# A change to a kernel

A Trainium2 kernel in Tile for eight cores. Each change is traced through the code before it is run; then its result is given, and at the end why.

## The inputs

From the reference program:

~~~python
D_MODEL = 2048
BATCH = 1
SEQ = 256
DEPTH = 1
GRID_W = 64
CTX_LEN = 256
MIX_WIDTH = D_MODEL
ATT_WIDTH = MIX_WIDTH // 2
RWKV_WIDTH = MIX_WIDTH - ATT_WIDTH
ATT_HEAD_DIM = 128
N_Q_HEADS = ATT_WIDTH // ATT_HEAD_DIM
N_KV_HEADS = 2
GQA_GROUP = N_Q_HEADS // N_KV_HEADS
KV_WIDTH = N_KV_HEADS * ATT_HEAD_DIM
WINDOW = 128
BLOCK = 128
ROPE_BASE = 10000.0
RWKV_HEAD_DIM = 64
N_RWKV_HEADS = RWKV_WIDTH // RWKV_HEAD_DIM
LORA_W = 64
LORA_A = 64
LORA_G = 128
N_DIR = 2
ATT_IN = ATT_WIDTH + 2 * KV_WIDTH
RWKV_IN = 3 * RWKV_WIDTH + N_DIR * (LORA_W + LORA_A) + LORA_G
IN_WIDTH = ATT_IN + RWKV_IN
D_FF = 4 * D_MODEL
N_MOD = 6
NORM_EPS = 1e-6
GN_EPS = 64e-5
kernel_name = 'hybrid_swa_rwkv7_diffusion_block'
_drawn_inputs = setup_float32
def setup_float32(seed: int = 0) -> dict:
    key = jax.random.key(0)
    ks = jax.random.split(key, 32)
    L, D, R = DEPTH, D_MODEL, RWKV_WIDTH
    f32 = jnp.float32
    def nrm(k, shape, scale):
        return jax.random.normal(k, shape, f32) * scale
    def gain(k, shape):
        return 1.0 + nrm(k, shape, 0.02)
    return {
        'x': nrm(ks[0], (BATCH, SEQ, D), 1.0),
        'c': nrm(ks[1], (BATCH, D), 1.0),
        'ctx': nrm(ks[2], (BATCH, CTX_LEN, D), 1.0),
        'c_ctx': nrm(ks[3], (D,), 1.0),
        'w_ada': nrm(ks[4], (L, D, N_MOD * D), D ** -0.5),
        'b_ada': nrm(ks[5], (L, N_MOD * D), 0.01),
        'g_pre_mix': gain(ks[6], (L, D)),
        'g_post_mix': gain(ks[7], (L, D)),
        'g_pre_mlp': gain(ks[8], (L, D)),
        'g_post_mlp': gain(ks[9], (L, D)),
        'w_in': nrm(ks[10], (L, D, IN_WIDTH), D ** -0.5),
        'attn_sink': nrm(ks[11], (L, N_Q_HEADS), 0.5),
        'rwkv_mu_prev': jax.random.uniform(ks[12], (L, RWKV_IN), f32, 0.0, 0.5),
        'rwkv_mu_next': jax.random.uniform(ks[13], (L, RWKV_IN), f32, 0.0, 0.5),
        'rwkv_w0': nrm(ks[14], (L, N_DIR, R), 0.5),
        'rwkv_w2': nrm(ks[15], (L, N_DIR, LORA_W, R), 0.5 * LORA_W ** -0.5),
        'rwkv_a0': nrm(ks[16], (L, N_DIR, R), 0.5),
        'rwkv_a2': nrm(ks[17], (L, N_DIR, LORA_A, R), 0.5 * LORA_A ** -0.5),
        'rwkv_g2': nrm(ks[18], (L, LORA_G, R), LORA_G ** -0.5),
        'rwkv_k_k': 0.85 + nrm(ks[19], (L, R), 0.05),
        'rwkv_k_a': 1.0 + nrm(ks[20], (L, R), 0.05),
        'rwkv_r_k': nrm(ks[21], (L, N_RWKV_HEADS, RWKV_HEAD_DIM), 0.1),
        'rwkv_ln_w': gain(ks[22], (L, R)),
        'rwkv_ln_b': nrm(ks[23], (L, R), 0.01),
        'w_out': nrm(ks[24], (L, D, D), D ** -0.5),
        'w_mlp_in': nrm(ks[25], (L, D, D_FF), D ** -0.5),
        'w_mlp_out': nrm(ks[26], (L, D_FF, D), D_FF ** -0.5),
    }
def setup_float32(seed=0):
    import zlib
    import numpy as np
    out = dict(_drawn_inputs(seed))
    spreads = {}
    factors = {'b_ada': 3.135,
     'g_pre_mix': 3.761,
     'g_post_mix': 4.946,
     'g_pre_mlp': 19.216,
     'g_post_mlp': 60.556,
     'attn_sink': 8.0,
     'rwkv_ln_w': 113.61,
     'rwkv_ln_b': 200.0,
     'rwkv_k_k': 4.992}
    for name, (base, spread) in spreads.items():
        noise = np.random.default_rng([zlib.crc32(name.encode()), seed]).standard_normal(out[name].shape)
        drawn = base * np.exp(spread * noise) if base else spread * noise
        out[name] = jnp.asarray(drawn.astype(out[name].dtype))
    for name, factor in factors.items():
        out[name] = (out[name] * factor).astype(out[name].dtype)
    return out
def setup_inputs():
    return {k: jnp.asarray(v).astype(jnp.bfloat16) for k, v in setup_float32(0).items()}
~~~

## The kernel

This version passes the check below. Parts that the changes do not touch are left out, as marked.

~~~python
import numpy as np
import ml_dtypes
from concourse import mybir
import concourse.bass as bass
from contextlib import ExitStack
A = mybir.AluOpType
F = mybir.ActivationFunctionType
BF = mybir.dt.bfloat16
FP = mybir.dt.float32
G8 = [list(range(8))]
LORA_SLOTS = [
    ("w", 0, 0, 0, 48, 0), ("w", 0, 1, 0, 16, 48),
    ("w", 1, 1, 16, 32, 0), ("w", 1, 2, 0, 32, 32),
    ("a", 0, 2, 32, 16, 0), ("a", 0, 3, 0, 48, 16),
    ("a", 1, 4, 0, 48, 0), ("a", 1, 5, 0, 16, 48),
    ("g", 0, 5, 16, 32, 0), ("g", 0, 6, 0, 48, 32), ("g", 0, 7, 0, 48, 80),
]
def input_shard_spec():
    return {}
def _consts():
    ident = np.eye(128, dtype=np.float32)
    t = np.arange(64)
    row, col = t[:, None], t[None, :]
    two = lambda m: np.concatenate([m, m], 0).astype(np.float32)
    kq = np.arange(128)
    parts = {"ident": ident, "bo": np.kron(np.eye(2), np.ones((64, 64))), "i64": two(np.eye(64)),
             "cen": np.kron(np.eye(2), np.eye(64) - 1.0 / 64)}
    parts["st0"], parts["st1"] = two(col > row), two(col < row)
    parts["in0"], parts["in1"] = two(col >= row), two(col <= row)
    for d in range(2):
        for lev in range(6):
            b = 2 << lev
            same = (row // b) == (col // b)
            rhalf, chalf = (row % b) >= b // 2, (col % b) >= b // 2
            m = same & ((rhalf & ~chalf) if d == 0 else (~rhalf & chalf))
            parts["l%d%d" % (d, lev)] = two(m | (row == col))
    parts["ones"] = np.ones((128, 128))
    parts["am0"] = np.where(kq[None, :] <= kq[:, None], 0.0, -1e30)
    parts["am1"] = np.where(kq[None, :] >= kq[:, None], 0.0, -1e30)
    inv = 10000.0 ** (-np.arange(32, dtype=np.float32) / 32)
    tok = np.arange(256)
# ... lines 42 to 60 left out
def kernel(tc, ins, outs):
    nc = tc.nc
    V, S, G, PE, SP = nc.vector, nc.scalar, nc.gpsimd, nc.tensor, nc.sync
    out = outs[0]
    ds = bass.ds
    X_ = mybir.AxisListType.X
# ... lines 67 to 72 left out
    def psum(shape, dt=FP, p=None):
        return (p or pp).tile(shape, dt, name="pb", tag="pb")
    def fps(shape, dt=FP):
        return psum(shape, dt, pf)
    def tl(shape, dt, name, p=None, tag=None):
        return (p or phase[0]).tile(shape, dt, name=name, tag=tag or name)
    SQ = float(np.sqrt(2048.0))
    streams = [0]
    class exchange:
        def __init__(self, outs_, n):
            streams[0] += 1
            self.es = ExitStack()
            self.cc = self.es.enter_context(tc.collective(replica_groups=G8, shared_outs=outs_, sems=n, stream="s%d" % streams[0]))
            self.sems = list(self.cc.sems)
        def send(self, dst, src, pattern, key="repeat"):
            sem = self.sems.pop(0)
            self.cc.remote_dma_broadcast_einops(dst, src, remote_sem=sem, **{key: pattern})
            self.cc.wait_inc(sem, 16, acquire=[dst])
        def close(self):
            self.es.close()
    def bcast(dst, src, pattern, key="repeat"):
        x = exchange([dst], 1)
        x.send(dst, src, pattern, key)
        x.close()
# ... lines 97 to 101 left out
    def C(k):
        o, n = coff[k]
        return cst[:, o:o + n]
# ... lines 105 to 113 left out
    S.dma_start(cst[:, 0:256], ctab[:, 0:256])
    S.preload_act_table_set("natural_log_exp_and_others")
    sp_pid = nc.sync.partition_id()
    g_pid = nc.gpsimd.partition_id()
# ... lines 118 to 123 left out
    KCH = ((0, 4), (4, 8), (8, 12), (12, 14), (14, 16))
# ... lines 125 to 138 left out
    def load_in(w, b, o_, n, c0=0):
        SP.dma_start(wb(w, b)[:, :, c0:c0 + n], winb[:, b, :, ds(sp_pid * n + o_, n)])
# ... lines 141 to 144 left out
    for i, n in enumerate(("rwkv_ln_w", "rwkv_ln_b")):
        SP.dma_start(rowsL[61 + i:62 + i, :], mys(ins[n]))
    SP.dma_start(sinkb[:], ins["attn_sink"][:, ds(sp_pid, 1)].to_broadcast([128, 1]))
    def load_lora(i0, i1):
        for i in range(i0, i1):
            kind, d, R, r0, n, l0 = LORA_SLOTS[i]
            if kind == "g":
                src = ins["rwkv_g2"][0, l0:l0 + n]
            else:
                src = ins["rwkv_w2" if kind == "w" else "rwkv_a2"][0, d, l0:l0 + n]
            SP.dma_start(wl[64 + r0:64 + r0 + n, i, :], src[:, ds(sp_pid * 128, 128)])
    epsn = tl([128, 4], FP, "epsn", pool)
    V.memset(epsn[:, 0:1], 1e-6)
    V.memset(epsn[:, 1:2], 64e-5)
    V.memset(epsn[:, 2:3], 20.0 * float(np.log(2.0)))
    V.memset(epsn[:, 3:4], float(2.0 ** -60))
    pE = fps([128, 64], BF)
    PE.transpose(pE[:], rowsE[:], C("ident")[0:64, 0:64])
    prmE = tl([128, 64], FP, "prmE", pool)
    V.tensor_copy(prmE[:], pE[:])
    e_ = tl([128, 32], FP, "e_", pool)
    S.activation(e_[:], prmE[:, 0:32], F.Exp, scale=-1.0)
    V.tensor_scalar(e_[:], e_[:], 1.0, None, A.add)
    V.reciprocal(e_[:], e_[:])
    sil = tl([128, 2, 16], BF, "sil", pool)
# ... lines 170 to 195 left out
    rst = tl([128, 4], FP, "rst", pool)
    V.tensor_reduce(rst[:], ssall[:].rearrange("p r t -> p t r"), axis=X_, op=A.add)
    S.activation(rst[:], rst[:], F.Ln, scale=1.0 / 2048, bias=epsn[:, 0:1])
    S.activation(rst[:], rst[:], F.Exp, scale=-0.5)
    xn = tl([128, 4, 256], BF, "xn", poolA)
    pxT = [psum([128, 2, 256], BF) for _ in range(2)]
    def tokens_t():
        for tt in range(4):
            V.tensor_scalar(xn[:, tt, :], xb[:, tt, :], rst[:, tt:tt + 1], None, A.mult)
            for b in range(2):
                PE.transpose(pxT[tt // 2][:, b, tt % 2 * 128:tt % 2 * 128 + 128], xn[:, tt, b * 128:b * 128 + 128], C("ident"))
    NW = 11
    pm = fps([128, 4, 2])
    for k0, k1 in KCH:
        for sb in range(4):
            for k in range(k0, k1):
                PE.matmul(pm[:, sb, :], wa1[:, k, sb // 2, (sb % 2) * 128:(sb % 2) * 128 + 128],
                          sil[:, :, k], start=(k == 0 and sb == 0), stop=(k == 15 and sb == 3), skip_group_check=True)
        if k1 == 8:
            tokens_t()
# ... lines 216 to 218 left out
    m1 = tl([128, 4, 2], FP, "m1", pool)
    V.tensor_tensor(m1[:], pm[:], prmE[:, 34:38].unsqueeze(2).to_broadcast([128, 4, 2]), A.add)
    gs = tl([128, 2, 2], FP, "gs", pool)
    V.scalar_tensor_tensor(gs[:], m1[:, 2:4, :], 1.0, prmE[:, 32:34].unsqueeze(2).to_broadcast([128, 2, 2]), A.add, A.mult)
    for b in range(2):
        for cx in range(2):
            sl = slice(cx * 256, cx * 256 + 256)
            a1, a2 = gs[:, b, 1 - cx:2 - cx], m1[:, b, 1 - cx:2 - cx]
            if cx == 0:
                V.tensor_scalar(hS[b][:, sl], pxT[cx][:, b, :], a1, a2, A.mult, A.add)
            else:
                S.activation(hS[b][:, sl], pxT[cx][:, b, :], F.Identity, scale=a1, bias=a2)
    for b in range(2):
        xh.send(hall[b][:], hS[b][:], "R p f -> S p R f")
    xh.close()
    allA = tl([112, 8, 512], BF, "allA")
    xa = exchange([allA[64:112], allA[0:64]], 2)
    pL = fps([128, 128], BF)
    PE.transpose(pL[:], rowsL[:], C("ident"))
# ... lines 238 to 246 left out
    load_lora(4, 8)
    col = lambda i, n=1: prm[:, i:i + n]
    KK, KA, RK, LNW, LNB = 58, 59, 60, 61, 62
    negm = tl([128, 4], FP, "negm")
    mcol = {"A": (64, 65), "k": (49, 52), "v": (50, 53), "r": (48, 51)}
    dg = {}
    for i, (nme, (p_, n_)) in enumerate(mcol.items()):
        V.tensor_tensor(negm[:, i:i + 1], col(p_), col(n_), A.add)
        V.tensor_scalar(negm[:, i:i + 1], negm[:, i:i + 1], -1.0, 1.0, A.mult, A.add)
        d_ = tl([128, 3, 128], BF, "dg" + nme)
        for j, sc in enumerate((col(p_), negm[:, i:i + 1], col(n_))):
            V.tensor_scalar(d_[:, j, :], C("ident"), sc, None, A.mult)
        dg[nme] = d_
    def project(w, m, x_only, pool_=None):
        N = 256 if x_only else 512
        ks = list(range(16))
        ps = []
        def go(n=16):
            if not ps:
                ps.append(psum([m, N], FP, pool_))
            p = ps[0]
            for k in ks[:n]:
                b, R = k // 8, k % 8
                PE.matmul(p[:], w[:, 2 * R + b, :], hall[b][:, R, 512 - N:512], start=(k == 0), stop=(k == 15))
            del ks[:n]
            return p
        return go
    def shift_in(p, m, x_only, nme, eng):
        nb = 1 if x_only else 2
        buf = tl([m, nb, 258], BF, "sh" + nme, tag="sh" + ("kA" if nme in "kA" else "vr"))
        G.memset(buf[:, :, 0:1], 0.0)
        G.memset(buf[:, :, 257:258], 0.0)
        src = p[:].rearrange("p (b t) -> p b t", b=nb)
        if eng is S:
            S.copy(buf[:, :, 1:257], src)
        else:
            V.tensor_copy(buf[:, :, 1:257], src)
        return buf
    def shift_mm(buf, m, x_only, nme, pool_=None):
        qs = []
        for h in range(1 if x_only else 2):
            q = psum([m, 256], FP, pool_)
            for j in range(3):
                PE.matmul(q[:], dg[nme][0:m, j, 0:m], buf[:, h, j:j + 256], start=(j == 0), stop=(j == 2))
            qs.append(q)
        return qs
    S.preload_act_table_set("exp_and_others")
    doA, doK = project(wA, 112, False), project(wK, 128, False)
    doA(8)
    doK(3)
    pA = doA()
    bufA = shift_in(pA, 112, False, "A", S)
    doK(3)
    sA = shift_mm(bufA, 112, False, "A")
    pK = doK()
    srcA = tl([112, 512], BF, "srcA")
    for h in range(2):
        V.tensor_copy(srcA[64:112, 256 * h:256 * h + 256], sA[h][64:112])
    xa.send(allA[64:112], srcA[64:112], "R p f -> S p R f")
    for h in range(2):
        S.copy(srcA[0:64, 256 * h:256 * h + 256], sA[h][0:64])
    xa.send(allA[0:64], srcA[0:64], "R p f -> S p R f")
    xa.close()
    V.tensor_copy(wV[0:1, 0, 0:1], srcA[0:1, 0:1])
    for b in range(2):
        load_in(wV, b, 3584, 128)
    for b in range(2):
        load_in(wQ, b, 0, 128)
    cmid = coff["ones"][0]
    SP.dma_start(cst[:, 256:cmid], ctab[:, 256:cmid])
    load_lora(8, 11)
    SP.dma_start(cst[:, cmid:], ctab[:, cmid:])
    w1 = tl([128, 16, 1024], BF, "w1", pool)
    w1v = ins["w_mlp_in"][0].rearrange("(k p) n -> p k n", p=128)
    def load_w1(k0, k1):
        for kc in range(k0, k1):
            SP.dma_start(w1[:, 4 * kc:4 * kc + 4, :], w1v[:, 4 * kc:4 * kc + 4, ds(sp_pid * 1024, 1024)])
    load_w1(0, 2)
    hb = tl([128, 6], FP, "hb")
    V.tensor_scalar(hb[:, 0:4], col(54, 4), 0.5, None, A.mult)
    V.tensor_scalar(hb[:, 4:5], col(KA), 0.5, None, A.mult)
    V.tensor_scalar(hb[:, 5:6], col(KA), -0.5, 1.0, A.mult, A.add)
    smask = tl([128, 8, 65], BF, "smask")
    G.memset(smask[:], 1.0)
    G.memset(smask[:, :, 0:1], 0.0)
    CDEC = -0.5 * float(np.exp(-0.5))
    ch = lambda t: t.rearrange("p (c t) -> p c t", t=64)
    thL = tl([112, 3, 512], BF, "thL")
    lxs = []
    for d in range(2):
        lx = tl([128, 8, 65], FP, "lx%d" % d)
        G.memset(lx[:, :, 0:1], 0.0)
        lxs.append(lx)
    st = [{}, {}]
    def lora_mm(src, i0):
        p = psum([128, 512])
        for j in range(2):
            PE.matmul(p[:], wl[64:112, i0 + j, :], src[64:112, LORA_SLOTS[i0 + j][2], :], start=(j == 0), stop=(j == 1))
        return p
    doR, doV = project(wR, 128, True), project(wV, 128, False, pf)
    bufK = shift_in(pK, 128, False, "k", V)
    doR(4)
    S.activation(thL[64:112, 0:2], allA[64:112, 0:2, :], F.Tanh)
    S.activation(thL[64:112, 2:3], allA[64:112, 2:3, :], F.Tanh)
    pws, pas = [], []
    for d in range(2):
        pws.append(lora_mm(thL, 2 * d))
        pas.append(lora_mm(allA, 4 + 2 * d))
    sK = shift_mm(bufK, 128, False, "k")
    pRr = doR()
    for d in range(2):
        q = st[d]
        S.activation(lxs[d][:, :, 1:65], ch(pws[d][:]), F.Tanh, scale=0.5, bias=hb[:, d:d + 1])
        q["tha"] = tl([128, 512], BF, "tha%d" % d)
        S.activation(q["tha"][:], pas[d][:], F.Tanh, scale=0.5, bias=hb[:, 2 + d:3 + d])
    sg = tl([112, 3, 256], BF, "sg")
    S.activation(sg[64:112], allA[64:112, 5:8, 256:512], F.Tanh, scale=0.5)
    S.preload_act_table_set("natural_log_exp_and_others")
    kbf = tl([128, 512], BF, "kbf")
    kkf = tl([128, 512], BF, "kkf", tag="Y0")
    sq = tl([128, 512], BF, "sq", tag="Y1")
    lnk = tl([128, 512], FP, "lnk", tag="rot")
    rk = tl([128, 512], BF, "rk", tag="T0_0")
    kk = tl([128, 512], BF, "kk")
    rbf = tl([128, 256], BF, "rbf")
    def scan(d):
        q = st[d]
        lx = lxs[d]
        V.tensor_scalar(lx[:, :, 1:65], lx[:, :, 1:65], CDEC, CDEC, A.mult, A.add)
        P = q["P"] = tl([128, 8, 65], FP, "P%d" % d)
        V.tensor_tensor_scan(P[:].rearrange("p c t -> p (c t)"), smask[:].rearrange("p c t -> p (c t)"),
                             lx[:].rearrange("p c t -> p (c t)"), 0.0, A.mult, A.add)
        q["am"] = tl([128, 512], BF, "am%d" % d)
        G.tensor_scalar(q["am"][:], q["tha"][:], -0.5, -0.5, A.mult, A.add)
        q["kf"] = tl([128, 512], BF, "kf%d" % d)
        G.tensor_scalar(q["kf"][:], q["tha"][:], hb[:, 4:5], hb[:, 5:6], A.mult, A.add)
    scan(0)
    for h in range(2):
        V.tensor_scalar(kkf[:, 256 * h:256 * h + 256], sK[h][:], col(KK), None, A.mult)
    V.tensor_tensor(sq[:], kkf[:], kkf[:], A.mult)
    pss = psum([128, 512])
    PE.matmul(pss[:], C("bo"), sq[:], start=True, stop=True)
    S.activation(lnk[:], pss[:], F.Ln, scale=float(2.0 ** 40), bias=epsn[:, 3:4])
    S.activation(rk[:], lnk[:], F.Exp, scale=-0.5, bias=epsn[:, 2:3])
    bufR = shift_in(pRr, 128, True, "r", V)
    doV(4)
    sR = shift_mm(bufR, 128, True, "r")[0]
    doV(6)
    scan(1)
    V.scalar_tensor_tensor(kk[:], rk[:], 1e12, kkf[:], A.min, A.mult)
    def exps(d):
        q = st[d]
        P = q["P"]
        ea = q["ea"] = tl([128, 512], BF, "ea%d" % d)
        eb = q["eb"] = tl([128, 512], BF, "eb%d" % d)
        lo, hi = P[:, :, 0:64], P[:, :, 1:65]
        S.activation(ch(ea[:]), lo if d == 0 else hi, F.Exp, scale=1.0 if d == 0 else -1.0)
        S.activation(ch(eb[:]), hi if d == 0 else lo, F.Exp, scale=-1.0 if d == 0 else 1.0)
    def stream(d):
        q = st[d]
        ar = q["ar"] = tl([128, 2, 8, 64], BF, "ar%d" % d)
        bt = q["bt"] = tl([128, 512], BF, "bt%d" % d)
        V.tensor_tensor(ar[:, 0], ch(kk[:]), ch(q["ea"][:]), A.mult)
        V.tensor_tensor(bt[:], kk[:], q["am"][:], A.mult)
        V.tensor_tensor(ar[:, 1, 4:8, :], ch(rbf[:]), ch(q["er"][:]), A.mult)
        V.tensor_tensor(bt[:], bt[:], q["eb"][:], A.mult)
    def stream_k(d):
        q = st[d]
        E = G if d else V
        kd = q["kd"] = tl([128, 512], BF, "kd%d" % d)
        kt = q["kt"] = tl([128, 512], BF, "kt%d" % d)
        E.tensor_tensor(kd[:], kbf[:], q["kf"][:], A.mult)
        E.tensor_tensor(kt[:], kd[:], q["eb"][:], A.mult)
    def exps_r(d):
        q = st[d]
        P = q["P"]
        q["er"] = tl([128, 256], BF, "er%d" % d)
        S.activation(ch(q["er"][:]), P[:, 4:8, 1:65] if d == 0 else P[:, 4:8, 0:64], F.Exp, scale=1.0 if d == 0 else -1.0)
    for d in range(2):
        exps(d)
        exps_r(d)
    for d in range(2):
        st[d]["D"] = tl([128, 8], FP, "D%d" % d)
        S.activation(st[d]["D"][:].unsqueeze(2), st[d]["P"][:, :, 64:65], F.Exp)
    G.tensor_scalar(sg[64:112], sg[64:112], 0.5, 0.5, A.mult, A.add)
    vbf = tl([128, 512], BF, "vbf")
    def v_shift():
        bufV = shift_in(doV(), 128, False, "v", S)
        yield
        sV = shift_mm(bufV, 128, False, "v", pf)
        for h in range(2):
            S.copy(vbf[:, 256 * h:256 * h + 256], sV[h][:])
        yield
    qk = tl([64, 2, 2, 256], BF, "qk")
    doQ = project(wQ, 128, True, pf)
    def q_evac():
        pQ = doQ()
        for hf in range(2):
            S.activation(qk[:, hf, 0, :], pQ[64 * hf:64 * hf + 64, :], F.Copy, scale=float(128.0 ** -0.5))
    HS = (slice(0, 64), slice(64, 128))
    i64b = tl([128, 8, 64], BF, "i64b")
    G.tensor_copy(i64b[:], C("i64").unsqueeze(1).to_broadcast([128, 8, 64]))
    def bc(k, n):
        return C(k).unsqueeze(1).to_broadcast([128, n, 64])
    def units(lo=0):
        for cc in range(lo // 2, 4):
            for h in range(2):
                for e in range(2):
                    yield cc, h, e, 2 * cc + h, 2 * cc + e
    def tokmajor(src, dst, eng):
        p = psum([128, 4, 128], BF)
        for cc in range(4):
            PE.transpose(p[:, cc, :], src(cc), C("ident"))
        pv = p[:].rearrange("p c (h x) -> p (c h) x", h=2)
        if eng is V:
            V.tensor_copy(dst, pv)
        else:
            S.copy(dst, pv)
    def scores(d, lhs):
        q = st[d]
        ps = [psum([128, 4, 2, 64]) for h in range(2)]
        for cc, h, e, u, c in units():
            lh = q[lhs][HS[h], 64 * c:64 * c + 64]
            n = 1 if c < 4 else 2
            PE.matmul(ps[h][HS[e], cc, 0:n, :], lh, q["ar"][HS[h], 0:n, c, :], start=True, stop=True)
        return ps
    def hv(t, h):
        return t.rearrange("p (c h) t -> p c h t", h=2)[:, :, h, :]
    def bd(p, lhs, rhs):
        for u in range(8):
            for e in range(2):
                PE.matmul(p[HS[e], u, :], lhs[HS[e], u, :], rhs[HS[e], u, :], start=True, stop=True)
    def prod(lhs, rhs):
        p = psum([128, 8, 64])
        bd(p, lhs, rhs)
        return p
    def t64(name, d, tag=None):
        return tl([128, 8, 64], BF, "%s%d" % (name, d), tag=tag and tag + str(d))
    def inv_mask(d, ps):
        q = st[d]
        q["BR"] = tl([128, 8, 2, 64], BF, "BR%d" % d)
        AI = q["AI"] = t64("AI", d)
        for h in range(2):
            V.tensor_tensor(hv(AI[:], h), ps[h][:, :, 0, :], bc("st%d" % d, 4), A.mult)
    def inv_diag(d):
        AI = st[d]["AI"]
        V.tensor_tensor(AI[:], AI[:], i64b[:], A.add)
        for e in range(2):
            G.tensor_copy(AID[d][HS[e], :, 64 * e:64 * e + 64], AI[HS[e]])
    def br_mask(d, ps):
        for h in range(2):
            V.tensor_tensor(hv(st[d]["BR"][:, 4:8, 1, :], h), ps[h][:, 2:4, 1, :], bc("in%d" % d, 2), A.mult)
    def inv_turn(d):
        q = st[d]
        p = psum([128, 8, 64])
        for u in range(8):
            for e in range(2):
                PE.matmul(p[HS[e], u, :], q["AI"][HS[e], u, :], C("i64")[HS[e], :], start=True, stop=True)
        return p
    def inv_first(d, p):
        q = st[d]
        T = q["T"] = t64("T0_", d, "T0_")
        V.tensor_tensor(T[:], p[:], bc("l%d0" % d, 8), A.mult)
    def inv_first_t(d):
        q = st[d]
        TT = q["TT"] = t64("TT0_", d)
        V.tensor_tensor(TT[:], q["AI"][:], bc("l%d0" % (1 - d), 8), A.mult)
    def inv_x(d, lev):
        q = st[d]
        if lev == 1:
            p = prod(q["AI"], q["T"])
        else:
            p = psum([128, 8, 64])
            for u in range(8):
                PE.matmul(p[:, u, :], AID[d][:, u, 0:128], q["T"][:, u, :], start=True, stop=True)
        q["Y"] = t64("Y", d, "Y")
        V.tensor_tensor(q["Y"][:], p[:], bc("l%d%d" % (d, lev), 8), A.mult)
    def inv_t(d, lev):
        q = st[d]
        if lev < 5:
            p1 = prod(q["TT"], q["Y"])
            q["T"] = t64("T%d_" % (lev % 2), d, "T%d_" % (lev % 2))
            S.copy(q["T"][:], p1[:])
        p2 = prod(q["Y"], q["TT"])
        q["TT"] = t64("TT%d_" % (lev % 2), d)
        if d == 1 and lev % 2:
            V.tensor_copy(q["TT"][:], p2[:])
        else:
            S.copy(q["TT"][:], p2[:])
    def k_scores(d):
        q = st[d]
        q["KR"] = tl([128, 8, 2, 64], BF, "KR%d" % d)
        ps = scores(d, "kt")
        for h in range(2):
            V.tensor_tensor(hv(q["KR"][:, :, 0, :], h), ps[h][:, :, 0, :], bc("st%d" % d, 4), A.mult)
            V.tensor_tensor(hv(q["KR"][:, 4:8, 1, :], h), ps[h][:, 2:4, 1, :], bc("in%d" % d, 2), A.mult)
    def lv(d):
        q = st[d]
        p = psum([128, 8, 64])
        for u in range(8):
            for e in range(2):
                PE.matmul(p[HS[e], u, :], q["KR"][HS[e], u, 0, :], vt[HS[e], u, :], start=True, stop=True)
        S.copy(q["al"][:, :, 1, :], p[:])
    def tok_a(d):
        q = st[d]
        q["al"] = tl([128, 8, 2, 64], BF, "al%d" % d)
        tokmajor(lambda cc: q["ar"][:, 0, 2 * cc:2 * cc + 2, :].rearrange("p c t -> p (c t)"), q["al"][:, :, 0, :], S)
    def tok_b(d, eng=S):
        tokmajor(lambda cc: st[d]["bt"][:, 128 * cc:128 * cc + 128], st[d]["BR"][:, :, 0, :], eng)
    def tok_k(d, eng=S):
        st[d]["ktk"] = t64("ktk", d)
        tokmajor(lambda cc: st[d]["kt"][:, 128 * cc:128 * cc + 128], st[d]["ktk"][:], eng)
    vt = tl([128, 8, 64], BF, "vt")
    def tok_v():
        p = psum([128, 4, 128])
        for cc in range(4):
            PE.matmul(p[:, cc, :], vbf[:, 128 * cc:128 * cc + 128], C("cen"), start=True, stop=True)
        S.copy(vt[:], p[:].rearrange("p c (h x) -> p (c h) x", h=2))
    kr = tl([64, 2, 512], BF, "kr")
    vr = tl([64, 2, 512], BF, "vr")
    rot = tl([64, 2, 2, 256], BF, "rot")
    qkr = tl([64, 2, 2, 256], BF, "qkr")
    vtok = tl([128, 4, 128], BF, "vtok")
    attT = tl([128, 256], BF, "attT", pool)
    sinkf = tl([128, 1], FP, "sinkf")
    PT = tl([128, 4, 256], BF, "PT", tag="rot")
    cosb = C("cos").rearrange("p (h t) -> p h t", h=2)
    sinb = C("sin").rearrange("p (h t) -> p h t", h=2)
    def att_kv():
        kv2 = nc.s_assert_within((g_pid >> 2) * 2, 0, 2, skip_runtime_bounds_check_because="the core index is below 8")
        G.tensor_copy(kr[:], allA[0:64, ds(kv2, 2), :])
        G.tensor_copy(qk[:, :, 1, :], kr[:, :, 256:512])
        G.tensor_tensor(qkr[:, :, 1, :], qk[:, :, 1, :], cosb[0:64], A.mult)
        G.tensor_copy(vr[:], allA[0:64, ds(kv2 + 4, 2), :])
    def att_rot(z):
        for a_, b_ in ((0, 32), (32, 0)):
            (G if z else V).tensor_tensor(rot[b_:b_ + 32, :, z, :], qk[a_:a_ + 32, :, z, :], sinb[a_:a_ + 32], A.mult)
        if z == 0:
            G.tensor_tensor(qkr[:, :, z, :], qk[:, :, z, :], cosb[0:64], A.mult)
        G.tensor_tensor(qkr[:, :, z, :], qkr[:, :, z, :], rot[:, :, z, :], A.add)
    def att_v():
        V.tensor_copy(sinkf[:], sinkb[:])
        pvt = fps([128, 4, 2, 64], BF)
        for blk in range(4):
            for hf in range(2):
                PE.transpose(pvt[:, blk, hf, :], vr[:, hf, 128 * blk:128 * blk + 128], C("ident")[0:64, 0:64])
        S.copy(vtok[:], pvt[:].rearrange("p b h t -> p b (h t)"))
    Prs = {}
    def att_s(qt):
        psc = fps([128, 512])
        for hf in range(2):
            lq = qkr[:, hf, 0, 128 * qt:128 * qt + 128]
            PE.matmul(psc[:, 0:256], lq, kr[:, hf, 0:256], start=(hf == 0), stop=False, skip_group_check=True)
            PE.matmul(psc[:, 256:512], lq, qkr[:, hf, 1, :], start=False, stop=False, skip_group_check=True)
        mo = 256 + 128 * (1 - qt)
        PE.matmul(psc[:, mo:mo + 128], C("ident"), C("am%d" % qt), start=False, stop=True, skip_group_check=True)
        mx = tl([128, 4], FP, "mx%d" % qt)
        V.tensor_reduce(mx[:, 0:1], psc[:], axis=X_, op=A.max)
        V.tensor_scalar(mx[:, 0:1], mx[:, 0:1], sinkf[:], -1.0, A.max, A.mult)
        Prs[qt] = (tl([128, 512], BF, "Pr%d" % qt, tag="vr" if qt == 0 else "Pr1"), mx, psc)
    def att_e(qt):
        Pr, mx, psc = Prs[qt]
        S.activation(Pr[:], psc[:], F.Exp, bias=mx[:, 0:1], accum_out=mx[:, 1:2])
        S.activation(mx[:, 2:3], sinkf[:], F.Exp, bias=mx[:, 0:1])
    def att_n(qt):
        Pr, mx, psc = Prs[qt]
        V.tensor_tensor(mx[:, 1:2], mx[:, 1:2], mx[:, 2:3], A.add)
        V.reciprocal(mx[:, 3:4], mx[:, 1:2])
        V.tensor_scalar(Pr[:], Pr[:], mx[:, 3:4], None, A.mult)
    def att_t(qt):
        ppt = psum([128, 4, 128], BF)
        for blk in range(4):
            PE.transpose(ppt[:, blk, :], Prs[qt][0][:, 128 * blk:128 * blk + 128], C("ident"))
        S.copy(PT[:, :, 128 * qt:128 * qt + 128], ppt[:])
    def att_o():
        pat = psum([128, 256])
        for blk in range(4):
            PE.matmul(pat[:], vtok[:, blk, :], PT[:, blk, :], start=(blk == 0), stop=(blk == 3))
        S.copy(attT[:], pat[:])
    gate = tl([128, 256], BF, "gate")
    bon = tl([128, 256], BF, "bon")
    rr = tl([128, 256], BF, "rr")
    bv = tl([128, 256], FP, "bv")
    gw = tl([128, 256], FP, "gw")
    def gate_():
        pg = fps([128, 256])
        for j in range(3):
            PE.matmul(pg[:], wl[64:112, 8 + j, :], sg[64:112, j, :], start=(j == 0), stop=(j == 2))
        S.copy(gate[:], pg[:])
        G.tensor_tensor(bon[:], st[0]["kd"][:, 256:512], st[1]["kd"][:, 256:512], A.add)
        G.tensor_scalar(rr[:], rbf[:], col(RK), 0.5, A.mult, A.mult)
        G.tensor_tensor(bon[:], bon[:], rr[:], A.mult)
    def bonus():
        pbn = fps([128, 256])
        PE.matmul(pbn[:], C("bo"), bon[:], start=True, stop=True)
        V.tensor_tensor(bv[:], pbn[:], vbf[:, 256:512], A.mult)
        G.tensor_scalar(bv[:], bv[:], col(LNB), None, A.add)
        G.tensor_tensor(bv[:], bv[:], gate[:], A.mult)
        G.tensor_scalar(gw[:], gate[:], col(LNW), None, A.mult)
    xmT = tl([128, 2, 16, 16], BF, "xmT", pool)
    def x_mine():
        pxm = psum([128, 16, 32], BF)
        for k in range(16):
            PE.transpose(pxm[:, k, :], xm[:, 128 * k:128 * k + 128], C("ident")[0:32, 0:32])
        S.copy(xmT[:].rearrange("p a k t -> p k a t"), pxm[:].rearrange("p k (a t) -> p k a t", a=2))
    wo = wa2 = poolB = xm = None
    def q_pass_and_loads():
        nonlocal wo, wa2, poolB, xm
        q_evac()
        esA.close()
        poolB = es.enter_context(tc.sbuf_pool(name="phB", bufs=1, side="left", reuse_waits="tile"))
        wo = tl([128, 2, 2048], BF, "wo", poolB)
        wa2 = tl([128, 16, 4, 256], BF, "wa2", poolB)
        for s_ in range(4):
            SP.dma_start(wa2[:, :, s_, :], wada[:, :, 2 + s_, ds(sp_pid * 256, 256)])
        xm = tl([32, 2048], BF, "xm", poolB)
        for a in range(2):
            SP.dma_start(xm[16 * a:16 * a + 16, :], ins["x"][0, ds(sp_pid * 16 + a * 128, 16), :])
        for i in range(2):
            SP.dma_start(wo[:, i, :], ins["w_out"][0, ds(sp_pid * 128 + i * 1024, 128), :])
        load_w1(2, 4)
    AID = [tl([128, 8, 192], BF, "AID0", tag="thL"), tl([128, 8, 128], BF, "AID1")]
    for d in range(2):
        G.memset(AID[d][:], 0.0)
    vs = v_shift()
    V.tensor_copy(rbf[:], sR[:])
    stream(0)
    for h in range(2):
        S.copy(kbf[:, 256 * h:256 * h + 256], sK[h][:])
    doV(6)
    ps0 = scores(0, "bt")
    next(vs)
    doQ(6)
    stream(1)
    ps1 = scores(1, "bt")
    doQ(6)
    inv_mask(0, ps0)
    inv_mask(1, ps1)
    inv_diag(0)
    inv_diag(1)
    q_pass_and_loads()
    pt0 = inv_turn(0)
    br_mask(0, ps0)
    inv_first(0, pt0)
    pt1 = inv_turn(1)
    next(vs)
    inv_first(1, pt1)
    inv_first_t(0)
    inv_first_t(1)
    br_mask(1, ps1)
    att_kv()
    one = lambda f, *a: (lambda: f(*a))
    pm2 = []
    mm2 = [(sb, k) for sb in range(8) for k in range(16)]
    def mods2(n):
        if not pm2:
            pm2.append(fps([128, 8]))
        for sb, k in mm2[:n]:
            PE.matmul(pm2[0][:, sb:sb + 1], wa2[:, k, sb // 2, (sb % 2) * 128:(sb % 2) * 128 + 128],
                      sil[:, 0, k:k + 1], start=(k == 0), stop=(k == 15))
        del mm2[:n]
    steps = [
        [one(stream_k, 0), one(tok_v)],
        [one(tok_a, 0), one(stream_k, 1)],
        [one(k_scores, 0)],
        [one(att_rot, 1), one(att_rot, 0), one(att_v)],
        [one(k_scores, 1)],
        [one(tok_a, 1), one(lv, 0)],
        [],
        [one(lv, 1), one(gate_), one(tok_k, 0, V), one(tok_b, 0, V)],
        [],
        [one(tok_b, 1), one(tok_k, 1), bonus],
    ]
    def more():
        for f in (steps.pop(0) if steps else ()):
            f()
    for lev in range(1, 6):
        for d in range(2):
            inv_x(d, lev)
        more()
        for d in range(2):
            inv_t(d, lev)
        more()
    def pq(d):
        q = st[d]
        q["PQ"] = tl([128, 8, 2, 64], BF, "PQ%d" % d, tag="P%d" % d)
        for g in range(2):
            p = psum([128, 4, 2, 64])
            for u in range(4):
                for e in range(2):
                    PE.matmul(p[HS[e], u, :, :].rearrange("p a t -> p (a t)"), q["TT"][HS[e], 4 * g + u, :],
                              q["al"][HS[e], 4 * g + u, :, :].rearrange("p a t -> p (a t)"), start=True, stop=True)
            if g == 0:
                S.copy(q["PQ"][:, 4 * g:4 * g + 4], p[:])
            else:
                V.tensor_copy(q["PQ"][:, 4 * g:4 * g + 4], p[:])
    def mg(d):
        q = st[d]
        ps = [psum([128, 4, 2, 64]) for e in range(2)]
        for cc, h, e, u, c in units():
            n = 1 if c < 4 else 2
            PE.matmul(ps[e][HS[h], cc, 0:n, :], q["PQ"][HS[e], u, 0, :], q["BR"][HS[e], u, 0:n, :], start=True, stop=True)
        q["MT"] = t64("MT", d, "am")
        q["GT"] = tl([128, 4, 64], BF, "GT%d" % d, tag="er%d" % d)
        for e in range(2):
            V.tensor_tensor(hv(q["MT"][:], e), ps[e][:, :, 0, :], i64b[:, 0:4, :], A.add)
        q["psG"] = ps
    def gt(d):
        q = st[d]
        for e in range(2):
            S.copy(hv(q["GT"][:], e), q["psG"][e][:, 2:4, 1, :])
    order = (list(range(8)), [3, 2, 1, 0, 7, 6, 5, 4])
    def nn(d):
        q = st[d]
        ps = q["N"] = [psum([128, 4, 64]) for e in range(2)]
        for cc, h, e, u, c in units():
            PE.matmul(ps[e][HS[h], cc, :], q["BR"][HS[e], u, 0, :], q["PQ"][HS[e], u, 1, :], start=(cc == 0), stop=False, skip_group_check=True)
            PE.matmul(ps[e][HS[h], cc, :], q["ktk"][HS[e], u, :], vt[HS[e], u, :], start=False, stop=True, skip_group_check=True)
    pq(0)
    pq(1)
# ... lines 767 to 778 left out
    Z = [None, None]
# ... lines 780 to 782 left out
    def y_local(d, cs):
        q = st[d]
        for cc, h, e, u, c in units(4):
            if cc == cs:
                PE.matmul(pya[HS[e], u - 4, :], q["BR"][HS[e], u, 1, :], q["PQ"][HS[e], u, 1, :], start=(d == 0 and u == 4), stop=False, skip_group_check=True)
                PE.matmul(pya[HS[e], u - 4, :], q["KR"][HS[e], u, 1, :], vt[HS[e], u, :], start=False, stop=(d == 1 and u == 7), skip_group_check=True)
    selz = tl([128, 8 * 129], BF, "selz", poolB)
    G.memset(selz[:], 0.0)
    G.tensor_copy(selz[:].rearrange("p (j w) -> p j w", w=129)[:, :, 0:128:8],
                  C("sel").unsqueeze(1).to_broadcast([128, 8, 16]))
    g8f = tl([128, 128], FP, "g8f", poolB)
    G.tensor_copy(g8f[:], C("g8"))
# ... lines 795 to 799 left out
    def m2_send(x, sl, dst):
        V.tensor_tensor(m2[:, sl], pm2[0][:, sl], prmE[:, 38 + sl.start:38 + sl.stop], A.add)
        x.send(dst[:], m2[:, sl], "R p f -> S p R f")
    def warm(n):
        p = fps([128, 512])
        for i in range(n):
            PE.matmul(p[:], C("ident"), wo[:, 0, 0:512], start=(i == 0), stop=(i == n - 1))
    pwo = []
    def w_att(a, n, p):
        PE.matmul(p[:], attT[:, 128 * a:128 * a + 128], wo[:, 0, 512 * n:512 * n + 512], start=True, stop=False)
        return p
    def w_att0(n, p):
        pwo.append(w_att(0, n, p))
    zsteps = [
        [one(y_local, 0, 2), one(mods2, 12)],
        [one(y_local, 0, 3), one(mods2, 12)],
        [one(y_local, 1, 2), one(mods2, 12)],
        [one(y_local, 1, 3), lambda: S.copy(y0[:], pya[:]), one(mods2, 12)],
        [one(att_t, 0), one(mods2, 8)],
        [one(att_t, 1), one(mods2, 4)],
        [],
    ]
    for s in range(7):
        for d in range(2):
# ... lines 824 to 827 left out
            if s:
                for h in range(2):
                    r = HS[h]
                    PE.matmul(p[r], q["MT"][r, c, :], Z[d][r, :], start=False, stop=True, skip_group_check=True)
            dc = c if d == 0 else cn
            V.tensor_scalar(Zn[:], p, q["D"][:, dc:dc + 1], None, A.mult)
            Z[d] = Zn
            Zx[d][cn] = Zn
# ... lines 836 to 843 left out
    for cc, h, e, u, c in units(4):
# ... lines 845 to 847 left out
        for d in range(2):
            for i, w in enumerate((st[d]["ar"][HS[h], 1, c, :], st[d]["GT"][HS[h], c - 4, :])):
                PE.matmul(pys[g][h][HS[e], :], w, Zx[d][c][HS[h], :], start=(d + i == 0), stop=(d + i == 2), skip_group_check=True)
    att_o()
    mods2(96 - 60)
    w_att0(0, psum([128, 512]))
    mq = lambda g: msq[:, 2 * g:2 * g + 2]
    for g in range(2):
        for h in range(2):
            V.tensor_tensor(y0[:, 2 * g + h, :], pys[g][h][:], y0[:, 2 * g + h, :], A.add)
            V.scalar_tensor_tensor(ysq[:], y0[:, 2 * g + h, :], 1.0, y0[:, 2 * g + h, :], A.mult, A.mult, accum_out=msq[:, 2 * g + h:2 * g + h + 1])
        S.activation(mq(g), mq(g), F.Ln, scale=1.0 / 64, bias=epsn[:, 1:2])
        S.activation(mq(g), mq(g), F.Exp, scale=-0.5)
    m2_send(xw, slice(0, 6), m2all)
    for g in range(2):
        V.tensor_tensor(yo[:, 2 * g:2 * g + 2], y0[:, 2 * g:2 * g + 2], mq(g).unsqueeze(2).to_broadcast([128, 2, 64]), A.mult)
        pyt = fps([128, 128], BF)
        PE.transpose(pyt[:], yo[:, 2 * g:2 * g + 2, :].rearrange("p h x -> p (h x)"), C("ident"))
# ... lines 866 to 869 left out
        V.tensor_tensor(yg[:], pyt[:], gw[:, gl], A.mult)
        V.tensor_tensor(recT[:, gl], yg[:], bv[:, gl], A.add)
    pwo.reverse()
    esR.close()
# ... lines 874 to 878 left out
    gg2 = tl([128, 16], FP, "gg2", pool)
    G.tensor_tensor(kb(gg1[:]), m2all[:, :, 0:2], kb(col(0, 16)), A.mult)
    G.tensor_copy(kb(sh2[:]), m2all[:, :, 2:4])
    G.tensor_scalar(kb(gs2[:]), m2all[:, :, 4:6], 1.0, None, A.add)
    G.tensor_tensor(gs2[:], gs2[:], col(16, 16), A.mult)
    def to_rows(src, name):
        z = tl([128, 2, 16, 8], BF, "z" + name)
        G.tensor_copy(z[:], src.rearrange("p (j k) t -> p k t j", k=2))
        o = tl([128, 2, 128], BF, name)
        def move():
            p = fps([128, 2, 128], BF)
            for k in range(2):
                PE.transpose(p[:, k, :], z[:, k].rearrange("p t j -> p (t j)"), C("ident"))
            S.copy(o[:], p[:])
        return o, move
    part = [[tl([128, 1024], BF, "part%d%d" % (a, i)) for i in range(2)] for a in range(2)]
    recv = [[tl([128, 1024], BF, "recv%d%d" % (a, i)) for i in range(2)] for a in range(2)]
    def put(x, rv, a, c0, n, p, eng, c_send=None):
        o = part[a][c0 // 1024]
        m = c0 % 1024
        if eng is V:
            V.tensor_copy(o[:, m:m + n], p)
        else:
            S.copy(o[:, m:m + n], p)
        if c_send is not None:
            x.send(rv[a][c0 // 1024][:, c_send:m + n], o[:, c_send:m + n], "R (S p) f -> S (R p) f", "rearrange")
    def w_out(a):
        for n in range(4):
            p = pwo.pop() if pwo else w_att(a, n, psum([128, 512]))
            PE.matmul(p[:], recT[:, 128 * a:128 * a + 128], wo[:, 1, 512 * n:512 * n + 512], start=False, stop=True)
            put(xw, recvw, a, 512 * n, 512, p[:], S if n % 2 else V, 0 if n % 2 else None)
    bt_ = lambda ap: ap.unsqueeze(1).to_broadcast([128, 16, 16])
    bk_ = lambda ap: ap.unsqueeze(2).to_broadcast([128, 16, 16])
    def inv_rms(s2, name):
        p = fps([128, 16])
        for k in range(16):
            PE.matmul(p[:], C("ones"), s2[:, k, :], start=(k == 0), stop=(k == 15))
        r = tl([128, 16], FP, "ir" + name)
        S.activation(r[:], p[:], F.Ln, scale=1.0 / 2048, bias=epsn[:, 0:1])
        S.activation(r[:], r[:], F.Exp, scale=-0.5)
        return r
    x1, h2all = [None, None], [tl([128, 8, 16, 16], BF, "h2all%d" % a) for a in range(2)]
    def norms(a):
        pmx = [psum([128, 8, 16]) for i in range(2)]
        s2 = tl([128, 16, 16], BF, "s2a%d" % a)
        u = tl([128, 16, 16], FP, "u%d" % a)
        for i in range(2):
            k8 = slice(8 * i, 8 * i + 8)
            for k in range(8):
                PE.matmul(pmx[i][:, k, :], recvw[a][i][:, 128 * k:128 * k + 128], C("sel"), start=True, stop=True)
            S.activation(s2[:, k8], pmx[i][:], F.Square)
            V.tensor_tensor(u[:, k8], pmx[i][:], gg1[:, k8].unsqueeze(2).to_broadcast([128, 8, 16]), A.mult)
        yield
        r1 = inv_rms(s2, "a%d" % a)
        x1[a] = tl([128, 16, 16], FP, "x1_%d" % a)
        V.tensor_tensor(u[:], u[:], bt_(r1[:]), A.mult)
        V.tensor_tensor(x1[a][:], u[:], xmT[:, a], A.add)
        s3 = tl([128, 16, 16], BF, "s2b%d" % a)
        S.activation(s3[:], x1[a][:], F.Square)
# ... lines 938 to 942 left out
        V.tensor_tensor(h2[:], h2[:], bt_(r2[:]), A.mult)
        V.tensor_tensor(h2b[:], h2[:], bk_(sh2[:]), A.add)
        x2.send(h2all[a][:].rearrange("p r k t -> p r (k t)"), h2b[:].rearrange("p k t -> p (k t)"), "R p f -> S p R f")
        if a == 1:
# ... lines 947 to 967 left out
    act = [tl([128, 8, 128], BF, "act%d" % a) for a in range(2)]
    def mlp_in(a, after_first=None):
        for fh in range(2):
            p = psum([128, 4, 128])
            for f in range(4):
                if fh == 0 and f == 1 and after_first:
                    after_first()
                for k in range(16):
                    PE.matmul(p[:, f, :].rearrange("p (r t) -> p r t", r=8), w1[:, k, 128 * (4 * fh + f):128 * (4 * fh + f) + 128],
                              h2all[a][:, :, k, :], start=(k == 0), stop=(k == 15))
            rl = tl([128, 4, 128], BF, "rl%d" % fh)
            S.activation(rl[:], p[:], F.Relu)
            V.tensor_tensor(act[a][:, 4 * fh:4 * fh + 4, :], rl[:], p[:], A.mult)
    def mlp_out(a, between=()):
        blocks = [(0, 512, V, None), (512, 512, S, 0), (1024, 512, V, None), (1536, 512, S, 0)]
        if a == 1:
            blocks[2:] = [(1024, 512, S, 0), (1536, 256, V, None), (1792, 256, S, 512)]
        for i, (c0, n, eng, snd) in enumerate(blocks):
            p = psum([128, n])
            for f in range(8):
                PE.matmul(p[:], act[a][:, f, :], w2[:, f, c0:c0 + n], start=(f == 0), stop=(f == 7))
            put(xm_, recv, a, c0, n, p[:], eng, snd)
            if i < len(between):
                next(between[i])
    def half1():
        next(nm[1])
        x2.close()
        w2v = ins["w_mlp_out"][0].rearrange("(k p) n -> p k n", p=128)
        for n in range(4):
            SP.dma_start(w2[:, :, 512 * n:512 * n + 512], w2v[:, ds(sp_pid * 8, 8), 512 * n:512 * n + 512])
    ov = out[0].flatten().rearrange("(a r q f) -> a q r f", a=2, r=8, q=128)
    def final(a):
# ... lines 1000 to 1009 left out
        pfs = fps([128, 1])
        PE.matmul(pfs[:], g8f[:], fs[:, 0:1], start=True, stop=True)
        S.activation(fs[:, 1:2], pfs[:], F.Ln, scale=1.0 / 2048, bias=epsn[:, 0:1])
        S.activation(fs[:, 1:2], fs[:, 1:2], F.Exp, scale=-0.5)
        ob = tl([128, 256], BF, "ob%d" % a)
        V.scalar_tensor_tensor(ob[:], fg[:], fs[:, 1:2], x1r[a][0][:].rearrange("p k f -> p (k f)"), A.mult, A.add)
        if a == 0:
            xm_.send(oall[a][:], ob[:], "R p f -> S p R f")
# ... lines 1018 to 1025 left out
    xm_ = exchange([r[:] for rr_ in recv for r in rr_] + [oall[0][:], oall[1][0:64], oall[1][64:128]], 8)
    G.tensor_tensor(kb(gg2[:]), m2gate[:], kb(col(32, 16)), A.mult)
    x1r = [to_rows(x1[a][:], "x1r%d" % a) for a in range(2)]
    gg2r = to_rows(gg2[:].unsqueeze(2).to_broadcast([128, 16, 16]), "gg2r")
    x1r[0][1]()
    gg2r[1]()
# ... lines 1032 to 1042 left out
~~~

## The check

Each version is built for the chip and then run in the instruction-level simulator with its race detector on. The run must end, and the outputs must be finite and agree with the reference within bounds. A version can fail by a data race, a semaphore race, a deadlock, NaN or inf, wrong values, a read of memory that it has not written, or a refusal by the build. The simulator fills memory that was never written with NaN and refuses most reads of bytes that still belong to an earlier tile. Tile gives a tile its slot at its first write; tiles of one tag take their slots in the order in which the code first writes them, while other ready work may be reordered; a deadlock over slots is found when the kernel is built. The race detector takes semaphore waits and drains, with what follows from them, as order. Queue order serves between TensorE's matmuls and transposes, except in the row-tile case below; on another engine it does not order a compute instruction's write after an earlier compute instruction's read, whatever the distance. It also counts as data races, when nothing orders them, two engines on one PSUM bank and 32-partition quadrant, reads included; two matmuls from different row tiles of one tiling mode into one bank and quadrant; and two Pool instructions in which different Q7 cores both read or both write the same 16 partitions, the cores being counted from each operand's start partition. A wait on an engine's compute instruction covers its earlier compute instructions. Most reads of SBUF or PSUM bytes last written under another tensor's name are refused, padding included.

## Change 1, to the kernel above

~~~diff
--- before.py
+++ after.py
@@ -345,55 +345,64 @@
         return p
     doR, doV = project(wR, 128, True), project(wV, 128, False, pf)
     bufK = shift_in(pK, 128, False, "k", V)
+    kbf = tl([128, 512], BF, "kbf")
+    kkf = tl([128, 512], BF, "kkf", tag="Y0")
+    sq = tl([128, 512], BF, "sq", tag="Y1")
+    ssk = tl([128, 512], FP, "ssk", tag="rot")
+    rk = tl([128, 512], BF, "rk", tag="T0_0")
+    kk = tl([128, 512], BF, "kk")
+    rbf = tl([128, 256], BF, "rbf")
+    sg = tl([112, 3, 256], BF, "sg")
     doR(4)
     S.activation(thL[64:112, 0:2], allA[64:112, 0:2, :], F.Tanh)
     S.activation(thL[64:112, 2:3], allA[64:112, 2:3, :], F.Tanh)
+    sK = shift_mm(bufK, 128, False, "k")
+    for h in range(2):
+        V.tensor_scalar(kkf[:, 256 * h:256 * h + 256], sK[h][:], col(KK), None, A.mult)
+    V.tensor_tensor(sq[:], kkf[:], kkf[:], A.mult)
     pws, pas = [], []
     for d in range(2):
         pws.append(lora_mm(thL, 2 * d))
         pas.append(lora_mm(allA, 4 + 2 * d))
-    sK = shift_mm(bufK, 128, False, "k")
-    pRr = doR()
-    for d in range(2):
-        q = st[d]
+    def decay_in(d):
         S.activation(lxs[d][:, :, 1:65], ch(pws[d][:]), F.Tanh, scale=0.5, bias=hb[:, d:d + 1])
-        q["tha"] = tl([128, 512], BF, "tha%d" % d)
-        S.activation(q["tha"][:], pas[d][:], F.Tanh, scale=0.5, bias=hb[:, 2 + d:3 + d])
-    sg = tl([112, 3, 256], BF, "sg")
-    S.activation(sg[64:112], allA[64:112, 5:8, 256:512], F.Tanh, scale=0.5)
-    S.preload_act_table_set("natural_log_exp_and_others")
-    kbf = tl([128, 512], BF, "kbf")
-    kkf = tl([128, 512], BF, "kkf", tag="Y0")
-    sq = tl([128, 512], BF, "sq", tag="Y1")
-    lnk = tl([128, 512], FP, "lnk", tag="rot")
-    rk = tl([128, 512], BF, "rk", tag="T0_0")
-    kk = tl([128, 512], BF, "kk")
-    rbf = tl([128, 256], BF, "rbf")
+    def rate_in(d):
+        st[d]["tha"] = tl([128, 512], BF, "tha%d" % d)
+        S.activation(st[d]["tha"][:], pas[d][:], F.Tanh, scale=0.5, bias=hb[:, 2 + d:3 + d])
     def scan(d):
-        q = st[d]
         lx = lxs[d]
         V.tensor_scalar(lx[:, :, 1:65], lx[:, :, 1:65], CDEC, CDEC, A.mult, A.add)
-        P = q["P"] = tl([128, 8, 65], FP, "P%d" % d)
+        P = st[d]["P"] = tl([128, 8, 65], FP, "P%d" % d)
         V.tensor_tensor_scan(P[:].rearrange("p c t -> p (c t)"), smask[:].rearrange("p c t -> p (c t)"),
                              lx[:].rearrange("p c t -> p (c t)"), 0.0, A.mult, A.add)
+    def rate_am(d):
+        q = st[d]
         q["am"] = tl([128, 512], BF, "am%d" % d)
         G.tensor_scalar(q["am"][:], q["tha"][:], -0.5, -0.5, A.mult, A.add)
+    def rate_kf(d):
+        q = st[d]
         q["kf"] = tl([128, 512], BF, "kf%d" % d)
         G.tensor_scalar(q["kf"][:], q["tha"][:], hb[:, 4:5], hb[:, 5:6], A.mult, A.add)
+    decay_in(0)
+    rate_in(0)
+    rate_am(0)
     scan(0)
-    for h in range(2):
-        V.tensor_scalar(kkf[:, 256 * h:256 * h + 256], sK[h][:], col(KK), None, A.mult)
-    V.tensor_tensor(sq[:], kkf[:], kkf[:], A.mult)
     pss = psum([128, 512])
     PE.matmul(pss[:], C("bo"), sq[:], start=True, stop=True)
-    S.activation(lnk[:], pss[:], F.Ln, scale=float(2.0 ** 40), bias=epsn[:, 3:4])
-    S.activation(rk[:], lnk[:], F.Exp, scale=-0.5, bias=epsn[:, 2:3])
-    bufR = shift_in(pRr, 128, True, "r", V)
+    pRr = doR()
+    decay_in(1)
+    S.copy(ssk[:], pss[:])
+    G.tensor_scalar(rk[:], ssk[:], 1e-24, -0.5, A.max, A.pow)
+    rate_in(1)
+    rate_am(1)
+    scan(1)
+    bufR = shift_in(pRr, 128, True, "r", S)
     doV(4)
     sR = shift_mm(bufR, 128, True, "r")[0]
-    doV(6)
-    scan(1)
-    V.scalar_tensor_tensor(kk[:], rk[:], 1e12, kkf[:], A.min, A.mult)
+    doV(4)
+    rate_kf(0)
+    rate_kf(1)
+    V.tensor_tensor(kk[:], rk[:], kkf[:], A.mult)
     def exps(d):
         q = st[d]
         P = q["P"]
@@ -428,7 +437,6 @@
     for d in range(2):
         st[d]["D"] = tl([128, 8], FP, "D%d" % d)
         S.activation(st[d]["D"][:].unsqueeze(2), st[d]["P"][:, :, 64:65], F.Exp)
-    G.tensor_scalar(sg[64:112], sg[64:112], 0.5, 0.5, A.mult, A.add)
     vbf = tl([128, 512], BF, "vbf")
     def v_shift():
         bufV = shift_in(doV(), 128, False, "v", S)
@@ -673,9 +681,12 @@
     stream(0)
     for h in range(2):
         S.copy(kbf[:, 256 * h:256 * h + 256], sK[h][:])
-    doV(6)
     ps0 = scores(0, "bt")
+    doV(8)
     next(vs)
+    S.activation(sg[64:112], allA[64:112, 5:8, 256:512], F.Tanh, scale=0.5)
+    S.preload_act_table_set("natural_log_exp_and_others")
+    G.tensor_scalar(sg[64:112], sg[64:112], 0.5, 0.5, A.mult, A.add)
     doQ(6)
     stream(1)
     ps1 = scores(1, "bt")
~~~

### Trace

1. Hunks, in order.
 - Tile calls for kbf, kkf (tag Y0), sq (Y1), rk (T0_0), kk, rbf and sg move up. `lnk` (tag rot, [128,512] FP) becomes `ssk` with the same tag, shape and dtype.
 - `shift_mm(bufK)`, the two kkf products and sq move ahead of the `lora_mm` loop.
 - The Tanh loop is split into `decay_in(d)` and `rate_in(d)`; the am and kf work leaves `scan` for `rate_am` and `rate_kf`.
 - Ln, Exp and min become `S.copy(ssk[:], pss[:])`, `G.tensor_scalar(rk..., 1e-24, -0.5, A.max, A.pow)` and a plain product for kk.
 - `doR()` moves after pss, and bufR is evacuated by S instead of V. doV runs 4, 4, 8 instead of 4, 6, 6.
 - sg's Tanh, its affine and the natural_log preload move behind `next(vs)`. `doV(8)` now follows `scores(0, "bt")`.

2. PSUM slots in pp, one bank per "pb" tile. The first writes now run pRr, sK0, sK1, pws0, pas0, pws1, pas1, pss, sR, then the two tiles of ps0. The pool's count is on left-out lines, so can any plausible count lock? The later code holds ps0 (2), ps1 (2) and pt0 together, since `br_mask(0, ps0)` comes after `inv_turn(0)`, so at least five exist.
 - With five, the first five are pRr, sK0, sK1, pws0, pas0. pws1 needs pws0 released by `decay_in(0)`, whose S instruction needs only pws0 and hb.
 - pas1 takes pas0's slot after `rate_in(0)`. pss takes pws1's after `decay_in(1)`, which stands before `S.copy(ssk...)` on S and needs nothing from pss.
 - sR takes a slot from pss, pas1 or pRr. Their readers, the ssk copy, `rate_in(1)` and the bufR copy, all precede sR's matmul and wait for no later PE work.
 With six the waits only thin out. No cycle arises.

3. Into the scores. sK0 and sK1 stay live until `S.copy(kbf..., sK[h][:])`, and sR until `V.tensor_copy(rbf[:], sR[:])`. Both are written ahead of `ps0 = scores(0, "bt")`. With five slots, three are held at worst and two serve ps0. ps1 follows the release of sK and sR, and their readers depend on no score. This closes on those two copies.

4. Chunk counts. `go` deletes `ks[:n]`. For doV: 4 leaves 12, 4 leaves 8, 8 leaves 0, so k = 15 with `stop` falls in `doV(8)`. Then `doV()` inside `v_shift` loops over an empty list and returns `ps[0]`. For doR: 4, then the remaining 12. Start stays at k = 0 in both. The pf tile for doV is first written at `doV(4)`, and doQ's still follows `next(vs)`, whose S copy releases pV. sV comes after `q_evac`, so the pf order is unchanged.

5. Does the split Tanh code leave a reader before its writer? `decay_in(0)` writes lx0[:, :, 1:65], with column 0 zeroed earlier by G; `scan(0)` follows. `rate_in(0)` writes tha0, then `rate_am(0)` reads it. d = 1 repeats the pattern before `scan(1)`. `rate_kf(0)` and `rate_kf(1)` come after both tha tiles; q["kf"] is first read in `stream_k`, a later step. am is read in `stream`, later too. The dictionary keys P, am, kf, tha all exist before use.

6. The normaliser's value. The old form is exp(-0.5·ln(2^40·s + 2^-60) + 20·ln 2), which is (s + 2^-100)^-0.5, capped at 1e12. The new one is max(s, 1e-24)^-0.5, whose largest value is 1e12 by itself. For ordinary s the two agree to bf16 rounding. At s = 0 the result is finite and kkf is 0. A negative base cannot occur, since `A.max` precedes `A.pow`. So no NaN and no scale slip.

7. Is the Pool instruction legal? GpSimd may not touch PSUM; the operand is `ssk`, an SBUF tile that S copied from pss, so that rule is kept. Input is FP and output BF, and both scalars are immediates. The Trainium skill does not say whether GpSimd's tensor_scalar takes a power operation. That remains the one open legality point; the printed lines give no sign of refusal.

8. Tag rot. ssk's last reader is now G (the pow), and the next tile of the tag, rot, is first written by `att_rot(1)`, also on G, at start partitions 32 and 0. Per the Trainium skill's GPSIMD page, consecutive Pool instructions are no barrier between the Q7 cores. Partitions 32 to 63 are read by cores 2 and 3 in the pow, and written by cores counted from partition 32, so queue order would not do. A chain of waits exists: G writes rk, V reads it in kk, `stream(0)` writes bt, PE makes ps0, V runs `inv_mask` and `AI + i64b`, and `G.tensor_copy(AID[d]...)` waits for that AI. That G copy stands before `att_kv` and `att_rot`. The write is ordered after the pow.

9. Tags Y0, Y1, T0_0. kkf's last reader is V's kk and sq's is PE's pss; rk's is kk. Y and T0_ are first written in `inv_x` and `inv_first`, after PE products that come down from kk, so V has waited on PE in between. rk has a new writer, G, and V's kk must wait for it across engines, a dependency Tile tracks. Sizes are unchanged at 1024 bytes for the bf16 tiles and 2048 for ssk.

10. Banks shared by two engines. sK is read by V (kkf) and later by S (kbf), a pair of reads in one bank. Both go through one tile, and same-bank pairs of engines are serialised there. pss is read only by S, pRr now only by S. No new pair remains open.

11. bufR on S. `shift_in` has G zero columns 0 and 257, and `S.copy` fills 1:257 with 256 columns from pRr. G's queue reaches those memsets after `rate_am(1)`, which waits for `rate_in(1)` on S, ahead of the bufR copy there. No loop between G and S. bufV reuses tag shvr after sR's matmuls.

12. sg and the table sets. sg is first written by the late Tanh on partitions 64 to 112, then scaled by G in place, then read in `gate_` over the same 48 partitions. allA is still live, for `att_kv` reads it afterwards. Tanh and Exp share `exp_and_others`, so exps, exps_r and D run before the natural_log preload; no Ln is printed between the two preloads. The next printed Ln is in the recurrent tail.

13. Forecast. Slot order, chunk counts, values and tag handovers all close. The riskiest new access is the reuse of ssk's bytes by rot across different Q7 cores, closed by G's wait for AI in `G.tensor_copy(AID[d]...)`. The remaining doubt is the builder's view of a power operation on GpSimd. A pass is expected.

Verdict before the run: it passes the check (chance of passing: 84 in 100).

### Result

The version was refused by the build.

~~~text
AssertionError: tensor_scalar on nc.gpsimd: op0=max and op1=pow must each be one of bypass, add, subtract, mult, max, min, is_equal, is_gt, is_ge, is_le, is_lt, the Pool engine's TENSOR_SCALAR op set (neuron-cc: NCC_IXCG966 "Instruction engine check failed (Pool)"; a bit-vector op pair is a Vector-engine-only form there, NCC_IBIR766). not_equal and the bit-vector ops run on nc.vector.tensor_scalar; divide, pow, mod and abs_max on neither engine's tensor_scalar
~~~

## Trying a fix

The build refuses a `tensor_scalar` on `nc.gpsimd` with op0=max and op1=pow. The change adds it in `G.tensor_scalar(rk[:], ssk[:], 1e-24, -0.5, A.max, A.pow)`. Step 7 left this legality open. The message lists max for the Pool engine but not pow, and adds that pow runs on neither engine's `tensor_scalar`, so moving the line to V cannot help. No other printed line uses pow. A repair must supply the inverse root another way. ScalarE's Ln and Exp, with the kernel's former constants, give (s + 2^-100)^-0.5; at s = 0 that is 2^50, so kk needs its min with 1e12 again. Ln needs the natural-log set, while the later Tanh call, on `sg`, is served by `exp_and_others`; preloads around the pair supply both and leave the moved lines in place.

~~~diff
--- before.py
+++ after.py
@@ -392,7 +392,9 @@
     pRr = doR()
     decay_in(1)
-    S.copy(ssk[:], pss[:])
-    G.tensor_scalar(rk[:], ssk[:], 1e-24, -0.5, A.max, A.pow)
     rate_in(1)
+    S.preload_act_table_set("natural_log_exp_and_others")
+    S.activation(ssk[:], pss[:], F.Ln, scale=float(2.0 ** 40), bias=epsn[:, 3:4])
+    S.activation(rk[:], ssk[:], F.Exp, scale=-0.5, bias=epsn[:, 2:3])
+    S.preload_act_table_set("exp_and_others")
     rate_am(1)
     scan(1)
@@ -403,5 +405,5 @@
     rate_kf(0)
     rate_kf(1)
-    V.tensor_tensor(kk[:], rk[:], kkf[:], A.mult)
+    V.scalar_tensor_tensor(kk[:], rk[:], 1e12, kkf[:], A.min, A.mult)
     def exps(d):
         q = st[d]
~~~

No pow remains, and Ln, Exp and the capped product are forms the passing kernel used. `rate_in(1)` moves ahead of the reader of pss; it needs only pas1, so pss, sR and the bufR copy still get their slots. The tile ssk keeps its tag and size, and S now reads it before rot reuses it. Two added table preloads and a hidden fault in the reordered PSUM or Pool work are the remaining risks; neither shows in the printed code. Chance of passing: 82 in 100.

The patched version passed the check.

The run confirms that the patched lines build and pass; the patched version was not run on a chip. The patch cures the fault: no `A.pow` is left. It gives up the part of the change that took the root off the scalar engine, and `rate_in(1)` now precedes the reader of pss. Neither that move, the two preloads nor the min with 1e12 was tested alone.

## Why change 1 failed

The rule that decides comes from the message: both operations of a `tensor_scalar` on `nc.gpsimd` must belong to the Pool engine's listed set. Operands, shapes and the order of events play no part. Before the change the root went through `F.Ln` and `F.Exp` on the scalar engine, and the printed `G.tensor_scalar` calls used only `A.mult` and `A.add`.

On a chip. The build refuses this version, so no program exists and nothing reaches a chip.

The trace in hindsight. Step 7 met the deciding line, left its legality open and then closed on "the printed lines give no sign of refusal". Silence was taken for permission. The printed code did give a hint: every other printed `G.tensor_scalar` uses only `A.mult` or `A.add`, `A.pow` stands nowhere else in the printed lines, and the inverse roots printed in full go through `F.Ln` and `F.Exp`. A new operation on an engine, with no printed precedent, deserved more doubt than an 84 percent chance of passing leaves; the exact list is known only from the message. Step 13 named this as the remaining doubt but ranked the reuse of `ssk`'s bytes as the riskiest access.

Step 2 derived "at least five" slots from `br_mask(0, ps0)` standing after `inv_turn(0)`; that does not follow. `br_mask(0, ps0)` needs nothing from pt0, so as ready work it may run before pt0's first write and release the ps0 banks. The pool's count stays unknown from the printed lines; the patched version, which keeps the same order of first writes to PSUM tiles, shows only that the count suffices.

To carry over. When a change moves arithmetic to `nc.gpsimd.tensor_scalar`, check each of its two ALU operations against the Pool set in the message; `pow` is outside it, and `nc.vector.tensor_scalar` does not take it either.
